# A change to a kernel

A Trainium2 kernel in Tile for eight cores. Each change is traced through the code before it is run; then its result is given, and at the end why.

## The inputs

From the reference program:

~~~python
D_MODEL = 2048
BATCH = 1
SEQ = 256
DEPTH = 2
N_MIXERS = 2
N_A_LAYERS = (DEPTH + 1) // 2
N_B_LAYERS = DEPTH // 2
DA_HEAD_DIM = 128
DA_HEADS = D_MODEL // (2 * DA_HEAD_DIM)
SW_HEAD_DIM = 64
SW_HEADS = D_MODEL // SW_HEAD_DIM
SW_KV_HEADS = SW_HEADS // 8
SW_GROUP = SW_HEADS // SW_KV_HEADS
SW_QKV_WIDTH = (SW_HEADS + 2 * SW_KV_HEADS) * SW_HEAD_DIM
WINDOW = 128
Q_BLOCK = 128
D_FF = 4 * D_MODEL
ROPE_THETA = 10000.0
LN_EPS = 1e-5
ALPHA = (2 * DEPTH) ** 0.25
BETA = (8 * DEPTH) ** -0.25
N_MOD = 6
kernel_name = "hybrid_diffattn_swa_sink_deepnorm_adaln"
_drawn_inputs = setup_float32
def setup_float32(seed: int = 0) -> dict:
    key = jax.random.key(0)
    ks = jax.random.split(key, 24)
    f32 = jnp.float32
    def nrm(k, shape, s):
        return jax.random.normal(k, shape, f32) * s
    D = D_MODEL
    return {
        "x": nrm(ks[0], (BATCH, SEQ, D), 1.0),
        "c": nrm(ks[1], (BATCH, D), 1.0),
        "w_ada": nrm(ks[2], (DEPTH, D, N_MOD * D), 0.2 * D ** -0.5),
        "b_ada": nrm(ks[3], (DEPTH, N_MOD * D), 0.02),
        "ln_mix_g": 1.0 + nrm(ks[4], (DEPTH, D), 0.02),
        "ln_mix_b": nrm(ks[5], (DEPTH, D), 0.02),
        "ln_mlp_g": 1.0 + nrm(ks[6], (DEPTH, D), 0.02),
        "ln_mlp_b": nrm(ks[7], (DEPTH, D), 0.02),
        "w_up": nrm(ks[8], (DEPTH, D, D_FF), D ** -0.5),
        "w_down": nrm(ks[9], (DEPTH, D_FF, D), BETA * D_FF ** -0.5),
        "a_w_qkv": nrm(ks[10], (N_A_LAYERS, D, 3 * D), D ** -0.5),
        "a_w_o": nrm(ks[11], (N_A_LAYERS, D, D), BETA * D ** -0.5),
        "a_lambda_q1": nrm(ks[12], (N_A_LAYERS, DA_HEAD_DIM), 0.1),
        "a_lambda_k1": nrm(ks[13], (N_A_LAYERS, DA_HEAD_DIM), 0.1),
        "a_lambda_q2": nrm(ks[14], (N_A_LAYERS, DA_HEAD_DIM), 0.1),
        "a_lambda_k2": nrm(ks[15], (N_A_LAYERS, DA_HEAD_DIM), 0.1),
        "a_subln_g": 1.0 + nrm(ks[16], (N_A_LAYERS, 2 * DA_HEAD_DIM), 0.02),
        "b_w_qkv": nrm(ks[17], (N_B_LAYERS, D, SW_QKV_WIDTH), D ** -0.5),
        "b_b_qkv": nrm(ks[18], (N_B_LAYERS, SW_QKV_WIDTH), 0.02),
        "b_sinks": nrm(ks[19], (N_B_LAYERS, SW_HEADS), 0.5),
        "b_w_o": nrm(ks[20], (N_B_LAYERS, D, D), BETA * D ** -0.5),
        "b_b_o": nrm(ks[21], (N_B_LAYERS, D), 0.02),
    }
def setup_float32(seed=0):
    import zlib
    import numpy as np
    out = dict(_drawn_inputs(seed))
    spreads = {}
    factors = {'a_lambda_q2': 3.091,
     'a_lambda_k2': 3.1,
     'a_subln_g': 22.42,
     'b_b_qkv': 7.227,
     'b_sinks': 8.0,
     'b_b_o': 3.819}
    for name, (base, spread) in spreads.items():
        noise = np.random.default_rng([zlib.crc32(name.encode()), seed]).standard_normal(out[name].shape)
        drawn = base * np.exp(spread * noise) if base else spread * noise
        out[name] = __import__('jax').numpy.asarray(drawn.astype(out[name].dtype))
    for name, factor in factors.items():
        out[name] = (out[name] * factor).astype(out[name].dtype)
    return out
def setup_inputs():
    return {k: jnp.asarray(v).astype(jnp.bfloat16) for k, v in setup_float32(0).items()}
~~~

## The kernel

This version passes the check below. Parts that the changes do not touch are left out, as marked.

~~~python
import math
import numpy as np
import ml_dtypes
from concourse import mybir, bass
F32 = mybir.dt.float32
BF = mybir.dt.bfloat16
ALU = mybir.AluOpType
ACT = mybir.ActivationFunctionType
AX = mybir.AxisListType.X
EPS = 1e-5
ALPHA = 4.0 ** 0.25
D = 2048
NEG = -1e30
GROUPS = [list(range(8))]
E8 = ("core_a", "core_b", "hbm")
def input_shard_spec():
    col3 = (None, None, E8)
    return {
        "w_up": col3,
        "w_down": (None, E8, None),
        "a_w_o": col3,
        "b_w_o": col3,
        "ln_mix_g": (None, E8),
        "ln_mix_b": (None, E8),
        "b_b_o": (None, E8),
        "b_sinks": (None, E8),
    }
def _tables():
    t = np.arange(256, dtype=np.float64)
    def rope(dim):
        inv = 1.0 / (10000.0 ** (np.arange(0, dim, 2, dtype=np.float64) / dim))
        ang = inv[:, None] * t[None, :]
        c, s = np.cos(ang), np.sin(ang)
        return np.concatenate([c, c], 0), np.concatenate([-s, s], 0)
    ca, sa = rope(128)
    cb, sb = rope(64)
    cb, sb = np.tile(cb, (2, 1)), np.tile(sb, (2, 1))
# ... lines 38 to 43 left out
    dup = np.zeros((128, 128))
    dup[i % 64, i] = 1
    duprot = np.zeros((128, 128))
# ... lines 47 to 53 left out
    return np.concatenate(
        [ident, perm_a, prev, causal, ca, sa, perm_b, dup, duprot, cb / 8, sb / 8, grp, sel], 1
    ).astype(ml_dtypes.bfloat16)
def kernel(tc, ins, outs):
# ... lines 58 to 61 left out
    NA, NB = 1024, 1920
    NSEM = 40
    SYNC = mybir.DependencyInfo(mybir.DependencyClass.Sync, mybir.DependencyReason.DATA)
    sp = nc.sync.partition_id()
    ap_ = nc.scalar.partition_id()
    with (
# ... lines 68 to 73 left out
        tc.psum_pool(name="mm", bufs=4) as pm,
        tc.psum_pool(name="ax", bufs=2) as px,
        tc.psum_pool(name="sc", bufs=2) as psc,
        tc.manual_schedule(engines={mybir.EngineType.PE, mybir.EngineType.Pool, mybir.EngineType.DVE, mybir.EngineType.Activation, mybir.EngineType.SP}),
    ):
        crow = cp.tile([16, 128], BF, name="crow")
        nc.scalar.dma_start(out=crow[:], in_=ins["c"][0].rearrange("(k p) -> k p", p=128))
        cst = cp.tile([128, NB], BF, name="cst")
        csu = cp.tile([128, 256], BF, name="csu")
        nc.scalar.dma_start(out=cst[:, 0:128], in_=table[:, 0:128])
        rowa = cp.tile([12, 256], BF, name="rowa")
        nc.scalar.dma_start(out=rowa[:], in_=ins["b_ada"][:, :].rearrange("l (s n) -> (l s) n", s=6)[:, bass.ds(ap_ * 256, 256)])
        nc.scalar.preload_act_table(ACT.Silu)
        xo = cp.tile([128, 2, 256], BF, name="xo")
        nc.sync.dma_start(out=xo[:], in_=x_in[0][:, bass.ds(sp * 256, 256)].rearrange("(h p) d -> p h d", p=128))
        rowb = cp.tile([8, 256], BF, name="rowb")
        rowc = cp.tile([6, 256], BF, name="rowc")
        nc.vector.memset(rowc[:], 0.0)
        row8 = cp.tile([8, 2, 256], BF, name="row8")
        sink = cp.tile([128, 4], BF, name="sink")
        bq = ins["b_b_qkv"][0]
        def small_loads_b():
            for n, nm in enumerate(("a_lambda_q1", "a_lambda_k1", "a_lambda_q2", "a_lambda_k2")):
                nc.gpsimd.dma_start(out=rowb[n // 2:1 + n // 2, 128 * (n % 2):128 * (n % 2) + 128], in_=ins[nm][:, :])
            nc.gpsimd.dma_start(out=rowb[2:3, :], in_=ins["a_subln_g"][:, :])
            for n, nm in enumerate(("ln_mix_g", "ln_mix_b")):
                nc.gpsimd.dma_start(out=rowb[3 + 2 * n:5 + 2 * n, :], in_=ins[nm][:, :])
            nc.gpsimd.dma_start(out=rowb[7:8, :], in_=ins["b_b_o"][:, :])
        def small_loads_c():
            gp = nc.gpsimd.partition_id()
            for n, nm in enumerate(("ln_mlp_g", "ln_mlp_b")):
                nc.gpsimd.dma_start(out=rowc[2 * n:2 + 2 * n, :], in_=ins[nm][:, bass.ds(gp * 256, 256)])
                nc.gpsimd.dma_start(out=row8[:, n, :], in_=ins[nm][1].rearrange("(c n) -> c n", c=8))
            nc.gpsimd.dma_start(out=rowc[4:5, :], in_=bq[bass.ds(gp * 256, 256)].unsqueeze(0))
            nc.gpsimd.dma_start(out=rowc[5:6, 0:64], in_=bq[bass.ds((gp // 2) * 64 + 2048, 64)].unsqueeze(0))
            nc.gpsimd.dma_start(out=rowc[5:6, 64:128], in_=bq[bass.ds((gp // 2) * 64 + 2304, 64)].unsqueeze(0))
            nc.gpsimd.dma_start(out=sink[:], in_=ins["b_sinks"][0].partition_broadcast(128))
        queue = []
        WINDOW = 5
        units = {}
        def throttled(i):
            if len(queue) >= WINDOW:
                tc.add_manual_dep(i.ins, queue[-WINDOW].ins.name, SYNC, reason="throttle")
            queue.append(i)
        W = {}
        def load(srcs, shape, key):
            t = wp.tile([128, 4096], BF, name="wt", tag="w")
            v = t[:].rearrange("p (a b) -> p a b", b=shape)
            part = 1024 // shape
            for a0 in range(4):
                for n, (s, c0, c1) in enumerate(srcs):
                    sl = slice(a0 * part, a0 * part + part)
                    i = nc.sync.dma_start(out=v[:, sl, c0:c1], in_=s[:, sl, :])
                    throttled(i)
                    if n == 0:
                        units[key + (a0,)] = i
            W[key] = v
        def kview(w):
            return w.rearrange("(k p) n -> p k n", p=128)
        def load_ada(l, s):
            v = kview(ins["w_ada"][l])
            load([(v[:, :, bass.ds(sp * 256 + 2048 * s, 256)], 0, 256)], 256, ("ada", l, s))
# ... lines 136 to 139 left out
        def load_mlp_up(l):
            v = kview(ins["w_up"][l])
            for n in range(4):
                load([(v[:, :, 256 * n:256 * n + 256], 0, 256)], 256, ("up", l, n))
        def load_mlp_down(l):
            v = kview(ins["w_down"][l])
            for n in range(4):
                load([(v[:, :, 512 * n:512 * n + 512], 0, 512)], 512, ("dn", l, n))
# ... lines 148 to 178 left out
        perm_b = cst[:, 1024:1152]
        dup = cst[:, 1152:1280]
        duprot = cst[:, 1280:1408]
        tCB, tSB = cst[:, 1408:1664], cst[:, 1664:1920]
        warm = cp.tile([128, 4], F32, name="warm")
        nc.vector.memset(warm[:], 0.0)
        ones = cp.tile([128, 128], BF, name="ones")
        nc.vector.memset(ones[:], 1.0)
        onesd = cp.tile([128, 2], BF, name="onesd")
        nc.vector.memset(onesd[:], 1.0 / D)
        epst = cp.tile([128, 1], F32, name="epst")
        nc.vector.memset(epst[:], EPS)
        pc = px.tile([128, 1024], BF, name="pc", tag="ax")
        nc.tensor.transpose(pc[:, 0:16], crow[:], ident[0:16, 0:16])
        cact = cp.tile([128, 16], BF, name="cact")
        nc.scalar.activation(cact[:], pc[:, 0:16], ACT.Silu)
        nc.scalar.preload_act_table_set("natural_log_exp_and_others")
        xT = cp.tile([128, 2, 2, 128], BF, name="xT")
        p = pm.tile([128, 2, 2, 128], BF, name="ptx", tag="mm")
# ... lines 198 to 201 left out
        pt = px.tile([128, 1024], BF, name="pt", tag="ax")
        for j in range(2):
            nc.tensor.transpose(pt[:, 12 * j:12 * j + 12], rowa[:, 128 * j:128 * j + 128], ident[0:12, 0:12])
        cola = cp.tile([128, 2, 12], F32, name="cola")
        nc.vector.tensor_copy(cola[:].rearrange("p a b -> p (a b)"), pt[:, 0:24])
        def ada_b(l, s):
            return cola[:, :, 6 * l + s]
        mod = {}
        def ada(l, s):
            ada_mm(l, s)()
        def ada_mm(l, s):
            w = W["ada", l, s]
            p = px.tile([128, 512], F32, name="pada", tag="ax")
            for j in range(2):
                for k in range(16):
                    nc.tensor.matmul(p[:, j:j + 1], w[:, k, 128 * j:128 * j + 128], cact[:, k:k + 1], start=(k == 0), stop=(k == 15))
            def finish():
                m = cp.tile([128, 2], F32, name=f"mod{l}{s}")
                if s in (1, 2, 4, 5):
                    nc.vector.scalar_tensor_tensor(m[:], p[:, 0:2], 1.0, ada_b(l, s), ALU.add, ALU.add)
                else:
                    nc.vector.tensor_tensor(m[:], p[:, 0:2], ada_b(l, s), ALU.add)
                mod[l, s] = m
            return finish
        HOLDS = [
            (("qkv0", 1, 0), ("h", 0, 1)),
# ... lines 228 to 236 left out
        def dest(shape, name, dt=BF):
            return cp.tile(shape, dt, name=name)
        shared = {}
        distinct = []
        for h in range(2):
            bo = dest([128, 8, 256], f"bo{h}")
            wd = 264 if h == 0 else 260
            bu = dest([128, 8, wd], f"bu{h}")
            br = dest([128, 8, 64], f"br{h}")
# ... lines 246 to 257 left out
        with tc.collective(replica_groups=GROUPS, shared_outs=[t[:] for t in distinct], sems=NSEM) as cc:
            sems = list(cc.sems)
            def send(key, src, **kw):
                d = shared[key]
                s = sems.pop()
                cc.remote_dma_broadcast_einops(d, src, remote_sem=s, **kw)
                cc.wait_inc(s, 16, acquire=[d])
            AG = dict(repeat="R p f -> S p R f")
            A2A = dict(rearrange="R p S f -> S p R f")
            send("warm", warm[:], **AG)
            small_loads_b()
            ev = {}
            ada(0, 1)
            ada(0, 0)
            for h in range(2):
                pay = payp.tile([128, 264], BF, name="payh", tag=f"pay{h}")
                for j in range(2):
                    ev["h", 0, h] = nc.vector.tensor_scalar(pay[:, 128 * j:128 * j + 128], xT[:, h, j, :], mod[0, 1][:, j:j + 1], mod[0, 0][:, j:j + 1], ALU.mult, ALU.add)
                send(("h", 0, h), pay[:, 0:256], **AG)
            load_rest()
            small_loads_c()
            def columns(rows, n, name):
                pt = px.tile([128, 1024], BF, name="pt" + name, tag="ax")
                for j in range(2):
                    nc.tensor.transpose(pt[:, n * j:n * j + n], rows[:, 128 * j:128 * j + 128], ident[0:n, 0:n])
                c = cp.tile([128, 2, n], F32, name="col" + name)
                nc.vector.tensor_copy(c[:].rearrange("p a b -> p (a b)"), pt[:, 0:2 * n])
                return c
            colb = columns(rowb, 8, "b")
            mix_g, mix_b = [[colb[:, :, 3 + 2 * n + l] for l in range(2)] for n in range(2)]
            bo_col = colb[:, :, 7]
            lam_init = 0.8 - 0.6 * math.exp(-0.3 * 0)
            lpf = cp.tile([128, 2], F32, name="lpf")
            onesf = cp.tile([128, 128], F32, name="onesf")
            nc.vector.memset(onesf[:], 1.0)
            nc.vector.tensor_tensor(lpf[:], colb[:, 0, 0:2], colb[:, 1, 0:2], ALU.mult)
            pl = px.tile([128, 512], F32, name="pl", tag="ax")
            nc.tensor.matmul(pl[:, 0:2], onesf[:], lpf[:], start=True, stop=True)
            lex = cp.tile([128, 2], F32, name="lex")
            nc.scalar.activation(lex[:], pl[:, 0:2], ACT.Exp)
            nlam = cp.tile([128, 1], F32, name="nlam")
            nc.vector.tensor_scalar(nlam[:], lex[:, 1:2], lex[:, 0:1], lam_init, ALU.subtract, ALU.subtract)
            gsub = cp.tile([128, 2], F32, name="gsub")
# ... lines 301 to 303 left out
            k0 = cp.tile([128, 2, 256], BF, name="k0")
            scale_a = 128 ** -0.5
            rot0 = {}
            def qkv0(h):
                d = shared["h", 0, h]
                for m in range(2):
                    qs = tp.tile([128, 2, 128], BF, name="qs", tag="qs", bufs=4)
                    p = pm.tile([128, 2, 128], F32, name="pqk", tag="mm")
                    for n in range(2):
                        for k in range(16):
                            nc.tensor.matmul(p[:, n, :], W["qkv0", m][:, k, 128 * n:128 * n + 128], d[:, k // 2, (k % 2) * 128:(k % 2) * 128 + 128], start=(k == 0), stop=(k == 15))
                    nc.scalar.activation(qs[:], p[:], ACT.Copy, scale=scale_a if m == 0 else 1.0)
                    rot0[h, m] = qs
                    yield
                pv = pm.tile([128, 512], F32, name="pv", tag="mm")
                for k in range(16):
                    nc.tensor.matmul(pv[:, 0:256], d[:, k // 2, (k % 2) * 128:(k % 2) * 128 + 128], W["qkv0", 2][:, k, :], start=(k == 0), stop=(k == 15))
                vt = cp.tile([128, 256], BF, name=f"vt{h}")
                nc.scalar.copy(vt[:], pv[:, 0:256])
                vtok[h] = vt
                yield
            def rope0(h, m):
                hs = slice(h * 128, h * 128 + 128)
                qs = rot0[h, m]
                pr = pm.tile([128, 2, 128], F32, name="prot", tag="mm")
                nc.tensor.matmul(pr[:], perm_a, qs[:], start=True, stop=True)
                t1 = tp.tile([128, 2, 128], BF, name="t1", tag=f"t1{m}")
                t2 = tp.tile([128, 2, 128], BF, name="t2", tag=f"t2{m}")
                nc.vector.tensor_tensor(t1[:], qs[:], tCA[:, hs].unsqueeze(1).to_broadcast([128, 2, 128]), ALU.mult)
                nc.vector.tensor_tensor(t2[:], pr[:], tSA[:, hs].unsqueeze(1).to_broadcast([128, 2, 128]), ALU.mult)
                if m == 0:
                    qk[h] = (t1, t2)
                else:
                    nc.vector.tensor_tensor(k0[:, :, hs], t1[:], t2[:], ALU.add)
            def attn0(h):
                nk = h + 1
                ks = slice(0, 128 * nk)
                s = psc.tile([128, 2, 256], F32, name="s", tag="s")
                for c in range(2):
                    for n in range(2):
                        nc.tensor.matmul(s[:, c, ks], qk[h][n][:, c, :], k0[:, c, ks], start=(n == 0), stop=False)
                    nc.tensor.matmul(s[:, c, h * 128:h * 128 + 128], ident, causal, start=False, stop=True)
                mx = tp.tile([128, 2], F32, name="mx")
                nc.vector.tensor_reduce(mx[:], s[:, 0:2, ks], AX, ALU.max, negate=True)
                e = tp.tile([128, 2, 256], BF, name="e", tag="e")
                sm = tp.tile([128, 2], F32, name="sm")
# ... lines 350 to 352 left out
                rc = tp.tile([128, 3], F32, name="rc")
                nc.vector.reciprocal(rc[:, 0:2], sm[:])
                nc.vector.tensor_scalar(rc[:, 2:3], rc[:, 1:2], nlam[:], None, ALU.mult)
                a = tp.tile([128, 256], BF, name="a")
                nc.vector.tensor_scalar(a[:, ks], e[:, 0, ks], rc[:, 0:1], None, ALU.mult)
                nc.vector.scalar_tensor_tensor(a[:, ks], e[:, 1, ks], rc[:, 2:3], a[:, ks], ALU.mult, ALU.add)
                pt_ = px.tile([128, 1024], BF, name="pat", tag="ax")
                for b in range(nk):
                    nc.tensor.transpose(pt_[:, b * 128:b * 128 + 128], a[:, b * 128:b * 128 + 128], ident)
                aT = tp.tile([128, 256], BF, name="aT")
                nc.vector.tensor_copy(aT[:, ks], pt_[:, ks])
                yield
                po = pm.tile([128, 512], F32, name="po", tag="mm")
                for b in range(nk):
                    nc.tensor.matmul(po[:, 0:256], aT[:, b * 128:b * 128 + 128], vtok[b][:], start=(b == 0), stop=(b == nk - 1))
                sq = tp.tile([128, 256], BF, name="sq")
                rs = tp.tile([128, 1], F32, name="rs")
                nc.scalar.activation(sq[:], po[:, 0:256], ACT.Square, scale=1.0 / 16.0, accum_out=rs[:])
                nc.scalar.activation(rs[:], rs[:], ACT.Ln, bias=epst[:])
                nc.scalar.activation(rs[:], rs[:], ACT.Exp, scale=-0.5)
                on = tp.tile([128, 256], BF, name="on")
                nc.scalar.activation(on[:], po[:, 0:256], ACT.Copy, scale=rs[:])
                yield
                pt_ = px.tile([128, 1024], BF, name="pot", tag="ax")
                o = tp.tile([128, 2, 128], BF, name="o")
                for j in range(2):
                    nc.tensor.transpose(pt_[:, j * 128:j * 128 + 128], on[:, j * 128:j * 128 + 128], ident)
                for j in range(2):
                    ev["o", 0, h] = nc.vector.tensor_scalar(o[:, j, :], pt_[:, j * 128:j * 128 + 128], gsub[:, j:j + 1], None, ALU.mult)
                send(("o", 0, h), o[:].rearrange("p a b -> p (a b)"), **AG)
                yield
            spare = []
            def heat(n):
                if not spare:
                    spare.append(psc.tile([128, 2, 256], F32, name="s", tag="s"))
                for _ in range(n):
                    nc.tensor.matmul(spare[0][:].rearrange("p a b -> p (a b)"), ident, cst[:, 512:1024], start=True, stop=True)
            k1 = cp.tile([128, 2, 256], BF, name="k1")
            ck = cp.tile([128, 2, 256], BF, name="ck")
            sk = cp.tile([128, 2, 256], BF, name="sk")
            ab_q = cp.tile([128, 3, 2], F32, name="abq")
            def zeros1():
                for h in range(2):
                    v1[h] = cp.tile([128, 2, 128], BF, name=f"vd{h}")
                    nc.gpsimd.memset(v1[h][:], 0.0)
                for t in (ck, sk):
                    nc.gpsimd.memset(t[:], 0.0)
            def tables1():
                for t, src in ((ck, tCB), (sk, tSB)):
                    nc.vector.tensor_scalar(t[0:64, 0, :], src[0:64], 8.0, None, ALU.mult)
                    nc.vector.tensor_scalar(t[64:128, 1, :], src[64:128], 8.0, None, ALU.mult)
            def qkv1(h):
                hs = slice(h * 128, h * 128 + 128)
                wd = 130 if h == 0 else 128
                d = shared["v", 0, h][:, :, 0:2 * wd].rearrange("p r (j t) -> p r j t", j=2)
                q1[h] = [None, None]
                def project(n):
                    p = pm.tile([128, 130], F32, name="pq1", tag="mm")
                    w = W["q1",] if n < 2 else W["kv1",]
                    c0 = 128 * n if n < 2 else 0
                    for k in range(16):
                        nc.tensor.matmul(p[:, 0:wd], w[:, k, c0:c0 + 128], d[:, k // 2, k % 2, 0:wd], start=(k == 0), stop=(k == 15))
                    return p
                def centre(n, p):
                    if h == 0:
                        nc.vector.tensor_tensor(ab_q[:, n, :], p[:, 128:130], abq_bias[:, n, :], ALU.add)
                    t = tp.tile([128, 128], F32, name=f"tq{n}", tag=("tup", "rup", "tq")[n])
                    nc.vector.scalar_tensor_tensor(t[:], st["v", 0, h][:, 0:128], ab_q[:, n, 0:1], p[:, 0:128], ALU.mult, ALU.subtract)
                    return t
                def normalize(n, t):
                    nc.vector.tensor_tensor(t[:], t[:], st["v", 0, h][:, 128:256], ALU.mult)
                    qs = tp.tile([128, 128], BF, name=f"qs1{n}")
                    nc.scalar.activation(qs[:], t[:], ACT.Identity, bias=ab_q[:, n, 1:2], scale=-1.0)
                    return qs
                def rope_q(n, qs):
                    pr = px.tile([128, 128], F32, name="prq", tag="ax")
                    nc.tensor.matmul(pr[:], perm_b, qs[:], start=True, stop=True)
                    t1 = tp.tile([128, 128], BF, name="t11", tag=f"t1{n}")
                    t2 = tp.tile([128, 128], BF, name="t21", tag=f"t2{n}")
                    nc.vector.tensor_tensor(t1[:], qs[:], tCB[:, hs], ALU.mult)
                    nc.vector.tensor_tensor(t2[:], pr[:], tSB[:, hs], ALU.mult)
                    q1[h][n] = (t1, t2)
                p2 = project(2)
                yield
                p0 = project(0)
                yield
                p1 = project(1)
                yield
                tk, t0 = centre(2, p2), centre(0, p0)
                kv = normalize(2, tk)
                qs0 = normalize(0, t0)
                yield
                pr = px.tile([128, 2, 128], F32, name="prk", tag="ax")
                nc.tensor.matmul(pr[:, 0, :], dup, kv[:], start=True, stop=True)
                nc.tensor.matmul(pr[:, 1, :], duprot, kv[:], start=True, stop=True)
                t3 = tp.tile([128, 2, 128], BF, name="t31")
                t4 = tp.tile([128, 2, 128], BF, name="t41")
                nc.vector.tensor_tensor(t3[:], pr[:, 0:1, :].to_broadcast([128, 2, 128]), ck[:, :, hs], ALU.mult)
                nc.vector.tensor_tensor(t4[:], pr[:, 1:2, :].to_broadcast([128, 2, 128]), sk[:, :, hs], ALU.mult)
                rope_q(0, qs0)
                nc.vector.tensor_tensor(k1[:, :, hs], t3[:], t4[:], ALU.add)
                yield
                qs1 = normalize(1, centre(1, p1))
                yield
                rope_q(1, qs1)
                pvt = px.tile([128, 1024], BF, name="pvt", tag="ax")
                nc.tensor.transpose(pvt[:, 0:128], kv[:], ident)
                yield
                for n in range(2):
                    nc.scalar.copy(v1[h][:, n, 64 * n:64 * n + 64], pvt[:, 64:128])
                yield
            def attn1(h):
                nk = h + 1
                ks = slice(0, 128 * nk)
                pairs = []
                for m in range(2):
                    s = spare.pop() if spare else psc.tile([128, 2, 256], F32, name="s", tag="s")
                    nm = tp.tile([128, 2], F32, name=f"nm{m}")
                    e = tp.tile([128, 2, 256], BF, name=f"e1{m}", tag=f"e{m}")
                    sm = tp.tile([128, 2], F32, name=f"sm{m}")
                    es = tp.tile([128, 2], F32, name=f"es{m}")
                    c = slice(2 * m, 2 * m + 2)
                    for n in range(2):
                        for i in range(2):
                            nc.tensor.matmul(s[:, n, ks], q1[h][m][i][:], k1[:, n, ks], start=(i == 0), stop=False)
                        nc.tensor.matmul(s[:, n, ks], ident, wmask if h else causal, start=False, stop=True)
                    nc.vector.tensor_reduce(nm[:], s[:, :, ks], AX, ALU.max, negate=True)
                    nc.vector.tensor_tensor(nm[:], nm[:], nsink[:, c], ALU.min)
                    nc.vector.tensor_tensor(es[:], nm[:], sinkf[:, c], ALU.add)
                    for n in range(2):
                        nc.scalar.activation(e[:, n, ks], s[:, n, ks], ACT.Exp, bias=nm[:, n:n + 1], accum_out=sm[:, n:n + 1])
                    nc.scalar.activation(es[:], es[:], ACT.Exp)
                    pairs.append((e, sm, es))
                    if m == 0:
                        yield
                yield
                pTs = []
                for m in range(2):
                    e, sm, es = pairs[m]
                    nc.vector.tensor_tensor(sm[:], sm[:], es[:], ALU.add)
                    nc.vector.reciprocal(sm[:], sm[:])
                    nc.vector.tensor_scalar(e[:, 0, ks], e[:, 0, ks], sm[:, 0:1], None, ALU.mult)
                    if m == 0:
                        nc.vector.tensor_scalar(e[:, 1, ks], e[:, 1, ks], sm[:, 1:2], None, ALU.mult)
                    else:
                        nc.scalar.activation(e[:, 1, ks], e[:, 1, ks], ACT.Copy, scale=sm[:, 1:2])
                for m in range(2):
                    e, sm, es = pairs[m]
                    pt_ = px.tile([128, 2, 2, 128], BF, name="pat1", tag="ax")
                    for n in range(2):
                        for b in range(nk):
                            nc.tensor.transpose(pt_[:, b, n, :], e[:, n, b * 128:b * 128 + 128], ident)
                    pT = tp.tile([128, 2, 2, 128], BF, name=f"pT{m}")
                    nc.scalar.copy(pT[:, 0:nk], pt_[:, 0:nk])
                    pTs.append(pT)
                    if m == 0:
                        yield
                yield
                o = tp.tile([128, 2, 128], BF, name="o")
                for m in range(2):
                    po = pm.tile([128, 128], F32, name="po1", tag="mm")
                    for n in range(2):
                        for b in range(nk):
                            nc.tensor.matmul(po[:], v1[b][:, n, :], pTs[m][:, b, n, :], start=(n == 0 and b == 0), stop=(n == 1 and b == nk - 1))
                    ev["o", 1, h] = nc.vector.tensor_copy(o[:, m, :], po[:])
                send(("o", 1, h), o[:].rearrange("p a b -> p (a b)"), **AG)
                yield
            def small(shape, name):
                return cp.tile(shape, F32, name=name)
            aff = {}
            def affine(kind, l, g, b, gate, ml, s_sc, s_sh):
                ab = cp.tile([128, 2, 2], BF, name=f"ab{kind}{l}")
                nc.vector.tensor_tensor(ab[:, :, 0], g, mod[ml, s_sc][:], ALU.mult)
                af = small([128, 2], f"af{kind}{l}")
                nc.vector.tensor_copy(af[:], ab[:, :, 0])
                ag = small([128, 2], f"ag{kind}{l}")
                nc.vector.tensor_tensor(ag[:], af[:], gate, ALU.mult)
                aff[kind, l] = (ab, af, ag, gate)
                for h in range(2):
                    ares(kind, l, h)
                def shift():
                    t = small([128, 2], f"abt{kind}{l}")
                    nc.vector.tensor_tensor(t[:], b, mod[ml, s_sc][:], ALU.mult)
                    nc.vector.tensor_tensor(ab[:, :, 1], t[:], mod[ml, s_sh][:], ALU.add)
                if (ml, s_sh) in mod:
                    shift()
                return shift
            ar = {}
            def ares(kind, l, h):
                if (kind, l) not in aff or (kind, l, h) not in res or (kind, l, h) in ar:
                    return
                t = zp.tile([128, 2, 128], F32, name="ares")
                for j in range(2):
                    nc.scalar.activation(t[:, j, :], res[kind, l, h][:, j, :], ACT.Copy, scale=aff[kind, l][1][:, j:j + 1])
                ar[kind, l, h] = t
            def push(kind, l, h, y):
                ab, af, ag, gate = aff[kind, l]
                wd = 130 if h == 0 else 128
                whole = payp.tile([128, 264], BF, name="pay", tag=f"pay{h}")[:, 0:2 * wd + 4]
                pay = whole[:, 0:2 * wd].rearrange("p (a b) -> p a b", a=2)
                zt = zp.tile([128, 2, 128], BF, name="z")
                zz = tp.tile([128, 2, 128], BF, name="zz")
                for j in range(2):
                    nc.vector.scalar_tensor_tensor(zt[:, j, :], y[:, j, 0:128], gate[:, j:j + 1], res[kind, l, h][:, j, :], ALU.mult, ALU.add)
                nc.scalar.activation(zz[:], zt[:], ACT.Square)
                for j in range(2):
                    nc.vector.scalar_tensor_tensor(pay[:, j, 0:128], y[:, j, 0:128], ag[:, j:j + 1], ar[kind, l, h][:, j, :], ALU.mult, ALU.add)
                z[kind, l, h] = zt
                yield
                if h == 0:
                    nc.vector.tensor_copy(pay[:, :, 128:130], ab[:])
                ps = px.tile([128, 512], F32, name="pst", tag="ax")
# ... lines 565 to 568 left out
                nc.vector.tensor_copy(hi, ps[:, 0:2])
                ev[kind, l, h] = nc.vector.tensor_tensor(whole[:, 2 * wd + 2:2 * wd + 4], ps[:, 0:2], hi, ALU.subtract)
                send((kind, l, h), whole, **AG)
                yield
            def rstd_of(mean, name):
                nv = tp.tile([128, 1], F32, name="nv" + name)
                nc.vector.tensor_scalar(nv[:], mean[:, 0:1], mean[:, 0:1], mean[:, 1:2], ALU.mult, ALU.subtract)
                rs = tp.tile([128, 1], F32, name="rs" + name)
                nc.scalar.activation(rs[:], nv[:], ACT.Ln, bias=epst[:], scale=-1.0)
                nc.scalar.activation(rs[:], rs[:], ACT.Exp, scale=-0.5)
                return rs
            def stats(kind, l, h):
                d = shared["s" + kind, l, h]
                ss = tp.tile([128, 2], F32, name="ss")
                nc.vector.tensor_reduce(ss[:], d.rearrange("p r (a f) -> p f r a", a=2), mybir.AxisListType.XY, ALU.add)
                rs = rstd_of(ss, "t")
                dg = tp.tile([128, 3, 128], BF, name="dg")
                nc.vector.tensor_scalar(dg[:, 0, :], ident, ss[:, 0:1], None, ALU.mult)
                yield
                nc.vector.tensor_scalar(dg[:, 1, :], ident, rs[:], None, ALU.mult)
                nc.vector.scalar_tensor_tensor(dg[:, 2, :], ident, rs[:], dg[:, 1, :], ALU.mult, ALU.subtract)
                yield
                ps = px.tile([128, 512], F32, name="pst2", tag="ax")
                nc.tensor.matmul(ps[:, 0:256], ones[:], dg[:, 0:2, :], start=True, stop=False)
                nc.tensor.matmul(ps[:, 128:256], ones[:], dg[:, 2, :], start=False, stop=True)
                t = zp.tile([128, 256], F32, name="st")
                nc.scalar.copy(t[:], ps[:, 0:256])
                st[kind, l, h] = t
                yield
            def residual(kind, l, h, nkey, ga, ba):
                s_ = st[kind, l, h]
                t = tp.tile([128, 2, 128], F32, name="rt", tag="rt")
                r = rp.tile([128, 2, 128], F32, name="res", tag="res")
                nc.vector.tensor_tensor(t[:], z[kind, l, h][:], s_[:, 0:128].unsqueeze(1).to_broadcast([128, 2, 128]), ALU.subtract)
                nc.vector.tensor_tensor(t[:], t[:], s_[:, 128:256].unsqueeze(1).to_broadcast([128, 2, 128]), ALU.mult)
                for j in range(2):
                    nc.scalar.activation(r[:, j, :], t[:, j, :], ACT.Identity, bias=ba[:, j:j + 1], scale=ga[:, j:j + 1])
                res[nkey + (h,)] = r
                ares(*nkey, h)
            def scaled(tag, src, m, add=None):
                r = small([128, 2], f"scl{tag}")
                if add is None:
                    nc.vector.tensor_scalar(r[:], src, m, None, ALU.mult)
                else:
                    nc.vector.scalar_tensor_tensor(r[:], src, m, add, ALU.mult, ALU.add)
                return r
            def wo(l, h):
                d = shared["o", l, h].rearrange("p r (j t) -> p r j t", j=2)
                p = pm.tile([128, 2, 256], F32, name="pwo", tag="mm")
                for j in range(2):
                    for k in range(16):
                        nc.tensor.matmul(p[:, j, 0:128], W["wo", l][:, k, j * 128:j * 128 + 128], d[:, k // 2, k % 2, :], start=(k == 0), stop=(k == 15))
                    yield
                yield from push("u", l, h, p)
            def up(l, h, lag=1):
                wd = 130 if h == 0 else 128
                d = shared["u", l, h][:, :, 0:2 * wd].rearrange("p r (j t) -> p r j t", j=2)
                if h == 0:
                    hid[l] = cp.tile([128, 8, 256], BF, name="hid")
                    ab_up[l] = small([128, 8, 2], f"abup{l}")
                s_ = t = None
                def finish(n, t):
                    nc.vector.tensor_tensor(t[:], t[:], s_[:, 128:256], ALU.mult)
                    r = tp.tile([128, 128], F32, name="rup")
                    nc.scalar.activation(r[:], t[:], ACT.Relu, bias=ab_up[l][:, n, 1:2], scale=-1.0)
                    nc.scalar.activation(hid[l][:, n, h * 128:h * 128 + 128], r[:], ACT.Square)
                ps, ts = {}, {}
                def evac(n):
                    if h == 0:
                        nc.vector.tensor_copy(ab_up[l][:, n, :], ps[n][:, 128:130])
                    if n:
                        finish(n - 1, ts[n - 1])
                    ts[n] = tp.tile([128, 128], F32, name="tup")
                    nc.vector.scalar_tensor_tensor(ts[n][:], s_[:, 0:128], ab_up[l][:, n, 0:1], ps[n][:, 0:128], ALU.mult, ALU.subtract)
                    if n == 7:
                        finish(7, ts[7])
                for n in range(8):
                    w = W["up", l, n // 2]
                    c0 = (n % 2) * 128
                    ps[n] = p = pm.tile([128, 512], F32, name="pup", tag="mm")
                    for k in range(16):
                        nc.tensor.matmul(p[:, 0:wd], w[:, k, c0:c0 + 128], d[:, k // 2, k % 2, 0:wd], start=(k == 0), stop=(k == 15))
                    if n > lag - 1:
                        s_ = st["u", l, h]
                        for m in range(lag + 1) if n == lag else (n,):
                            evac(m)
                    yield
            def down0(h):
                src = cp.tile([128, 8, 256], BF, name=f"dsrc{h}")
                for g in range(4):
                    w = W["dn", 0, g]
                    for f in range(4):
                        if f % 2 == 0:
                            p = pm.tile([128, 2, 128], F32, name="pdn", tag="mm")
                        for k in range(8):
                            nc.tensor.matmul(p[:, f % 2, :], w[:, k, f * 128:f * 128 + 128], hid[0][:, k, h * 128:h * 128 + 128], start=(k == 0), stop=(k == 7))
                        if f % 2:
                            dst = src[:, 2 * g + f // 2, :]
                            s_ = p[:].rearrange("p a b -> p (a b)")
                            if f // 2:
                                ev["r", 0, h] = nc.vector.tensor_copy(dst, s_)
                            else:
                                nc.scalar.copy(dst, s_)
                            if (g, f) == (3, 3):
                                send(("r", 0, h), src[:], **A2A)
                            yield
            def fold0(h):
                d = shared["r", 0, h]
                p = pm.tile([128, 2, 128], F32, name="pfold", tag="mm")
                for r in range(8):
                    nc.tensor.matmul(p[:].rearrange("p a b -> p (a b)"), ident, d[:, r, :], start=(r == 0), stop=(r == 7))
                yield
                yield from push("v", 0, h, p)
            def resend(h):
                r = res["t", 1, h]
                src = cp.tile([128, 8, 2, 2, 16], BF, name=f"rsrc{h}")
                for j in range(2):
                    v = r[:, j, :].rearrange("p (s t) -> p s t", s=8)
                    nc.vector.tensor_copy(src[:, :, 0, j, :], v)
                    nc.vector.tensor_tensor(src[:, :, 1, j, :], v, src[:, :, 0, j, :], ALU.subtract)
                send(("res", 1, h), src[:].rearrange("p s a j t -> p s (a j t)"), **A2A)
            def down1(h):
                whole = cp.tile([128, 2, 8, 16, 8], BF, name=f"dsrc{h}")
                order = [(q // 2, q % 2) if h == 0 else (q % 8, q // 8) for q in range(16)]
                ps = {}
                def evac(q):
                    c, half = order[q]
                    dst = whole[:, half, :, :, c]
                    s_ = ps[q][:].rearrange("p (s t) -> p s t", s=8)
                    gt = xgate[:, c, half:half + 1]
                    if q % 2:
                        nc.vector.tensor_scalar(dst, s_, gt, None, ALU.mult)
                    else:
                        nc.scalar.activation(dst, s_, ACT.Copy, scale=gt)
                    if c == 7:
                        send(("r", 2, h, half), whole[:, half].rearrange("p s t c -> p s (t c)"), **A2A)
                for q in range(16):
# ... lines 706 to 709 left out
                    ps[q] = p = pm.tile([128, 128], F32, name="pdl", tag="mm")
# ... lines 711 to 714 left out
                    if h == 0:
# ... lines 716 to 718 left out
                        if q == 15:
                            evac(14)
                            evac(15)
                    else:
                        evac(q - 1)
                        evac(q)
                    yield
            grow = cp.tile([128, 2, 256], F32, name="grow")
            def rows1():
                pr = pm.tile([128, 512], F32, name="prow", tag="mm")
                nc.tensor.matmul(pr[:], sel8, row8[:].rearrange("p a b -> p (a b)"), start=True, stop=True)
                nc.scalar.copy(grow[:].rearrange("p a b -> p (a b)"), pr[:])
                nc.vector.tensor_copy(grpf[:], csu[:, 0:128])
            sel8 = csu[0:8, 128:256]
            grpf = small([128, 128], "grpf")
            def tail(h):
                dr = shared["res", 1, h].rearrange("p c (a j t) -> p a j t c", a=2, j=2)
                rst = tp.tile([128, 2, 2, 128], BF, name="rst")
                nc.vector.tensor_copy(rst[:].rearrange("p a j (t c) -> p (a j) t c", c=8), dr.rearrange("p a j t c -> p (a j) t c"))
                ps, sps = [], []
                for j in range(2):
                    d = shared["r", 2, h, j]
                    p = pm.tile([128, 128], F32, name="pfl", tag="mm")
# ... lines 742 to 745 left out
                    sp_ = tp.tile([128, 2], F32, name=f"sfp{j}")
                    junk = tp.tile([128, 128], BF, name="junk")
                    nc.scalar.activation(junk[:], p[:], ACT.Square, accum_out=sp_[:, 1:2])
                    nc.vector.tensor_reduce(sp_[:, 0:1], p[:], AX, ALU.add)
                    ps.append(p)
                    sps.append(sp_)
                    yield
                pg = px.tile([128, 512], F32, name="pg", tag="ax")
                for j in range(2):
                    nc.tensor.matmul(pg[:, 0:2], grpf[:], sps[j][:], start=(j == 0), stop=(j == 1))
                mean = tp.tile([128, 2], F32, name="meanf")
                nc.vector.tensor_copy(mean[:], pg[:, 0:2])
                rs = rstd_of(mean, "f")
                t = tp.tile([128, 2, 128], F32, name="tf")
                fo = tp.tile([128, 256], BF, name="fo")
                for j in range(2):
                    nc.vector.scalar_tensor_tensor(t[:, j, :], ps[j][:], mean[:, 0:1], grow[:, 0, 128 * j:128 * j + 128], ALU.subtract, ALU.mult)
                nc.vector.scalar_tensor_tensor(fo[:], t[:].rearrange("p a b -> p (a b)"), rs[:], grow[:, 1, :], ALU.mult, ALU.add)
                send(("f", 1, h), fo[:], **AG)
                nc.sync.dma_start(out=out[0][h * 128:h * 128 + 128, :].flatten().rearrange("(r p n) -> p r n", r=8, n=256), in_=shared["f", 1, h])
                yield
            def go(g, n=99):
                for _ in range(n):
                    if next(g, g) is g:
                        break
            qa, qb, aa, ab_ = qkv0(0), qkv0(1), attn0(0), attn0(1)
            go(qa, 1)
            go(qb, 1)
            go(qa, 1)
            rope0(0, 0)
            rope0(0, 1)
            go(qb, 1)
            go(qa)
            go(aa, 1)
            rope0(1, 0)
            go(qb)
            go(aa, 1)
            rope0(1, 1)
            go(aa, 1)
            go(ab_, 1)
            go(aa)
            ada(0, 2)
            go(ab_, 1)
            go(ab_, 1)
            for h in range(2):
                res["u", 0, h] = rp.tile([128, 2, 128], F32, name="res", tag="res")
                nc.vector.tensor_scalar(res["u", 0, h][:], xT[:, h], ALPHA, None, ALU.mult)
            ada(0, 4)
            go(ab_)
            ada(0, 3)
            affine("u", 0, mix_g[0], mix_b[0], mod[0, 2], 0, 4, 3)
            wa, wb = wo(0, 0), wo(0, 1)
            go(wa, 3)
            go(wa)
            go(wb)
            colc = columns(rowc, 6, "c")
            mlp_g, mlp_b = [[colc[:, :, 2 * n + l] for l in range(2)] for n in range(2)]
            abq_bias = cp.tile([128, 3, 2], F32, name="abqb")
# ... lines 804 to 806 left out
            nsink = cp.tile([128, 4], F32, name="nsink")
            nc.vector.tensor_scalar(nsink[:], sink[:], -1.0, None, ALU.mult)
            sinkf = cp.tile([128, 4], F32, name="sinkf")
            nc.vector.tensor_copy(sinkf[:], sink[:])
            ga0 = scaled("a", mix_g[0], ALPHA)
            ba0 = scaled("b", mix_b[0], ALPHA)
            ua, ub = up(0, 0), up(0, 1)
            sa, sb = stats("u", 0, 0), stats("u", 0, 1)
            go(ua, 1)
            go(sa)
            go(ua, 5)
            go(sb, 2)
            go(ua)
            go(ub, 1)
            go(sb)
            go(ub, 2)
            residual("u", 0, 0, ("v", 0), ga0, ba0)
            go(ub, 3)
            da, db = down0(0), down0(1)
            zeros1()
            go(da, 4)
            go(ub)
            tables1()
            go(da)
            ada(0, 5)
            go(db, 2)
            ada(1, 1)
            shift0 = affine("v", 0, mlp_g[0], mlp_b[0], mod[0, 5], 1, 1, 0)
            fa, fb = fold0(0), fold0(1)
            go(fa, 2)
            ada(1, 0)
            shift0()
            go(fa)
            go(db, 1)
            residual("u", 0, 1, ("v", 0), ga0, ba0)
            go(db, 1)
            qa, qb = qkv1(0), qkv1(1)
            aa, ab_ = attn1(0), attn1(1)
            sa, sb = stats("v", 0, 0), stats("v", 0, 1)
            go(sa, 2)
            go(qa, 2)
            go(sa)
            go(qa, 2)
            go(db, 2)
            go(qa, 1)
            go(db, 1)
            go(qa, 1)
            go(aa, 1)
            go(qa, 1)
            go(aa, 1)
            go(db)
            go(qa)
            mod12 = ada_mm(1, 2)
            go(aa)
            wa, wb = wo(1, 0), wo(1, 1)
            mod14 = ada_mm(1, 4)
            mod12()
            ga1 = scaled("a1", mlp_g[0], ALPHA)
            gb = small([128, 2], "gbo")
            nc.vector.tensor_tensor(gb[:], mod[1, 2][:], bo_col, ALU.mult)
            ba1 = scaled("b1", mlp_b[0], ALPHA, gb[:])
            residual("v", 0, 0, ("u", 1), ga1, ba1)
            go(fb, 1)
            mod14()
            shift1 = affine("u", 1, mix_g[1], mix_b[1], mod[1, 2], 1, 4, 3)
            go(fb)
            go(wa, 2)
            mod13 = ada_mm(1, 3)
            go(wa, 1)
            mod13()
            shift1()
            go(wa)
            go(qb, 2)
            go(sb, 2)
            go(qb, 1)
            go(sb)
            go(qb, 3)
            go(ab_, 1)
            go(qb)
            ua, ub = up(1, 0), up(1, 1)
            sa, sb = stats("u", 1, 0), stats("u", 1, 1)
            heat(4)
            go(ab_, 1)
            go(ua, 1)
            go(sa, 2)
            heat(6)
            go(ab_, 1)
            go(sa)
            go(ua, 1)
            go(ab_, 1)
            go(ua, 2)
            go(ab_)
            residual("v", 0, 1, ("u", 1), ga1, ba1)
            ga2 = scaled("a2", mix_g[1], ALPHA)
            ba2 = scaled("b2", mix_b[1], ALPHA)
            go(ua, 3)
            heat(3)
            go(wb, 3)
            go(ua, 1)
            go(wb)
            ada(1, 5)
            send("gate", mod[1, 5][:], **AG)
            rows1()
            da, db = down1(0), down1(1)
            ta, tb = tail(0), tail(1)
            residual("u", 1, 0, ("t", 1), ga2, ba2)
            resend(0)
            go(da, 1)
            go(sb, 2)
            go(ub, 1)
            go(sb)
            go(ub)
            go(da, 3)
            residual("u", 1, 1, ("t", 1), ga2, ba2)
            resend(1)
            go(da)
            go(db, 2)
            go(ta, 1)
            go(db, 1)
            go(ta, 1)
            go(db, 1)
            go(ta, 1)
            go(db, 2)
            go(tb, 1)
            go(db)
            go(ta)
            go(tb)
            for unit, event in HOLDS:
                tc.add_manual_dep(units[unit].ins, ev[event].ins.name, SYNC, reason="hold")
~~~

## The check

Each version is built for the chip and then run in the instruction-level simulator with its race detector on. The run must end, and the outputs must be finite and agree with the reference within bounds. A version can fail by a data race, a semaphore race, a deadlock, NaN or inf, wrong values, a read of memory that it has not written, or a refusal by the build. The simulator fills memory that was never written with NaN and refuses most reads of bytes that still belong to an earlier tile. Tile gives a tile its slot at its first write; tiles of one tag take their slots in the order in which the code first writes them, while other ready work may be reordered; a deadlock over slots is found when the kernel is built.

## Change 1, to the kernel above

~~~diff
--- before.py
+++ after.py
@@ -432,26 +432,44 @@
                     nc.vector.tensor_tensor(t1[:], qs[:], tCB[:, hs], ALU.mult)
                     nc.vector.tensor_tensor(t2[:], pr[:], tSB[:, hs], ALU.mult)
                     q1[h][n] = (t1, t2)
+                def rope_k(kv):
+                    pr = px.tile([128, 2, 128], F32, name="prk", tag="ax")
+                    nc.tensor.matmul(pr[:, 0, :], dup, kv[:], start=True, stop=True)
+                    nc.tensor.matmul(pr[:, 1, :], duprot, kv[:], start=True, stop=True)
+                    t3 = tp.tile([128, 2, 128], BF, name="t31")
+                    t4 = tp.tile([128, 2, 128], BF, name="t41")
+                    nc.vector.tensor_tensor(t3[:], pr[:, 0:1, :].to_broadcast([128, 2, 128]), ck[:, :, hs], ALU.mult)
+                    nc.vector.tensor_tensor(t4[:], pr[:, 1:2, :].to_broadcast([128, 2, 128]), sk[:, :, hs], ALU.mult)
+                    return t3, t4
+                def add_k(t3, t4):
+                    nc.vector.tensor_tensor(k1[:, :, hs], t3[:], t4[:], ALU.add)
                 p2 = project(2)
                 yield
-                p0 = project(0)
-                yield
-                p1 = project(1)
-                yield
-                tk, t0 = centre(2, p2), centre(0, p0)
-                kv = normalize(2, tk)
-                qs0 = normalize(0, t0)
-                yield
-                pr = px.tile([128, 2, 128], F32, name="prk", tag="ax")
-                nc.tensor.matmul(pr[:, 0, :], dup, kv[:], start=True, stop=True)
-                nc.tensor.matmul(pr[:, 1, :], duprot, kv[:], start=True, stop=True)
-                t3 = tp.tile([128, 2, 128], BF, name="t31")
-                t4 = tp.tile([128, 2, 128], BF, name="t41")
-                nc.vector.tensor_tensor(t3[:], pr[:, 0:1, :].to_broadcast([128, 2, 128]), ck[:, :, hs], ALU.mult)
-                nc.vector.tensor_tensor(t4[:], pr[:, 1:2, :].to_broadcast([128, 2, 128]), sk[:, :, hs], ALU.mult)
-                rope_q(0, qs0)
-                nc.vector.tensor_tensor(k1[:, :, hs], t3[:], t4[:], ALU.add)
-                yield
+                if h == 0:
+                    kv = normalize(2, centre(2, p2))
+                    yield
+                    add_k(*rope_k(kv))
+                    yield
+                    p0 = project(0)
+                    yield
+                    p1 = project(1)
+                    yield
+                    qs0 = normalize(0, centre(0, p0))
+                    rope_q(0, qs0)
+                    yield
+                else:
+                    p0 = project(0)
+                    yield
+                    p1 = project(1)
+                    yield
+                    tk, t0 = centre(2, p2), centre(0, p0)
+                    kv = normalize(2, tk)
+                    qs0 = normalize(0, t0)
+                    yield
+                    tt = rope_k(kv)
+                    rope_q(0, qs0)
+                    add_k(*tt)
+                    yield
                 qs1 = normalize(1, centre(1, p1))
                 yield
                 rope_q(1, qs1)
@@ -514,7 +532,7 @@
                     for n in range(2):
                         for b in range(nk):
                             nc.tensor.matmul(po[:], v1[b][:, n, :], pTs[m][:, b, n, :], start=(n == 0 and b == 0), stop=(n == 1 and b == nk - 1))
-                    ev["o", 1, h] = nc.vector.tensor_copy(o[:, m, :], po[:])
+                    ev["o", 1, h] = nc.scalar.copy(o[:, m, :], po[:])
                 send(("o", 1, h), o[:].rearrange("p a b -> p (a b)"), **AG)
                 yield
             def small(shape, name):
@@ -839,71 +857,75 @@
             go(fa)
             go(db, 1)
             residual("u", 0, 1, ("v", 0), ga0, ba0)
-            go(db, 1)
+            go(db, 2)
             qa, qb = qkv1(0), qkv1(1)
             aa, ab_ = attn1(0), attn1(1)
             sa, sb = stats("v", 0, 0), stats("v", 0, 1)
             go(sa, 2)
-            go(qa, 2)
-            go(sa)
-            go(qa, 2)
-            go(db, 2)
             go(qa, 1)
             go(db, 1)
+            go(sa)
+            go(qa, 1)
+            go(db, 1)
+            go(qa, 1)
+            go(qa, 2)
+            go(db)
+            go(qa, 1)
             go(qa, 1)
             go(aa, 1)
             go(qa, 1)
             go(aa, 1)
-            go(db)
             go(qa)
             mod12 = ada_mm(1, 2)
+            go(aa, 1)
+            mod12()
             go(aa)
             wa, wb = wo(1, 0), wo(1, 1)
+            go(fb, 1)
+            go(fb, 1)
             mod14 = ada_mm(1, 4)
-            mod12()
+            go(fb)
             ga1 = scaled("a1", mlp_g[0], ALPHA)
             gb = small([128, 2], "gbo")
             nc.vector.tensor_tensor(gb[:], mod[1, 2][:], bo_col, ALU.mult)
             ba1 = scaled("b1", mlp_b[0], ALPHA, gb[:])
             residual("v", 0, 0, ("u", 1), ga1, ba1)
-            go(fb, 1)
             mod14()
             shift1 = affine("u", 1, mix_g[1], mix_b[1], mod[1, 2], 1, 4, 3)
-            go(fb)
+            heat(3)
             go(wa, 2)
             mod13 = ada_mm(1, 3)
             go(wa, 1)
             mod13()
             shift1()
             go(wa)
+            go(qb, 3)
+            go(sb, 2)
+            go(sb)
             go(qb, 2)
-            go(sb, 2)
-            go(qb, 1)
-            go(sb)
-            go(qb, 3)
-            go(ab_, 1)
-            go(qb)
             ua, ub = up(1, 0), up(1, 1)
             sa, sb = stats("u", 1, 0), stats("u", 1, 1)
-            heat(4)
+            go(ua, 1)
+            go(sa, 2)
+            go(ab_, 1)
+            go(qb, 1)
+            go(sa)
+            go(ua, 1)
+            go(qb)
             go(ab_, 1)
             go(ua, 1)
-            go(sa, 2)
-            heat(6)
             go(ab_, 1)
-            go(sa)
             go(ua, 1)
-            go(ab_, 1)
-            go(ua, 2)
             go(ab_)
             residual("v", 0, 1, ("u", 1), ga1, ba1)
             ga2 = scaled("a2", mix_g[1], ALPHA)
             ba2 = scaled("b2", mix_b[1], ALPHA)
             go(ua, 3)
+            heat(1)
+            go(wb, 3)
             heat(3)
-            go(wb, 3)
+            go(wb)
             go(ua, 1)
-            go(wb)
             ada(1, 5)
             send("gate", mod[1, 5][:], **AG)
             rows1()
~~~

### Trace

1. Hunks in order.
 - qkv1: `rope_k` and `add_k` become helpers (tag "ax" tile `prk`; `t31`, `t41`; `k1`). For h=0 the order becomes project(2), centre/normalize 2, K rope, project(0), project(1), Q0. For h=1 the old order stays.
 - attn1: `ev["o", 1, h]` and the `po` evacuation move from DVE to `nc.scalar.copy`.
 - Driver: `db`, `sa`, `qa`, `aa`, `mod12`, `fb`, `mod14`, `heat`, `qb`, `ua`, `ab_`, `wb` are re-interleaved. This touches PSUM tags "mm" (4 slots), "ax" (2), "s" (2) and the HOLDS events.

2. Yields of the new qkv1(0): p2 (1), kv (2), `add_k` (3), p0 (4), p1 (5), `rope_q(0)` (6), qs1 (7), `rope_q(1)` and `pvt` (8), v1 (9). Is `st["v", 0, 0]` set before yield 2? The driver runs `go(sa, 2)`, `go(qa, 1)`, `go(db, 1)`, `go(sa)`, `go(qa, 1)`. stats has three yields and `go(sa)` runs `st[kind, l, h] = t` before the second `go(qa, 1)`. Closed.

3. Does attn1(0) find its operands? After `go(qa, 1)`, `go(qa, 2)`, `go(db)`, `go(qa, 1)`, `go(qa, 1)`, qa stands at yield 7, so `q1[0][0]` (yield 6) and `k1[:, :, 0:128]` (yield 3) exist at the first `go(aa, 1)`. The next `go(qa, 1)` sets `q1[0][1]`, and the second `go(aa, 1)` reads it. `go(qa)` writes `v1[0]` before the final `go(aa)`. `ck` and `sk` are written by `zeros1()` and `tables1()` earlier. `ab_q[:, n, :]` is written in `centre` at h=0 for n=2, 0, 1, each before its own use and all before h=1. Closed.

4. down0(1) yields 8 times. Calls: `go(db, 2)`, `go(db, 1)`, `go(db, 2)`, `go(db, 1)`, `go(db, 1)` make 7, and `go(db)` runs the eighth, which sends ("r", 0, 1). The old calls 2, 1, 1, 2, 1, rest also finish it. `fold0(1)` is first advanced after that. Closed.

5. "mm" slots. Around qa: p2 is live across one `pdn`; then p0 and p1 across one `pdn`, three of four. Around qb: `go(qb, 3)` leaves p2, p0, p1. `go(qb, 2)` runs `centre(2, p2)` and `centre(0, p0)` and leaves p1. `go(ua, 1)` adds `pup` 0, and `go(qb, 1)` frees p1 through `centre(1, p1)`. The next `go(ua, 1)` allocates `pup` 1 and evacuates 0 and 1. The peak is three, with no slot waiting on a later reader.

6. "ax" slots, where a pending `pada` holds one of two.
 - `mod12 = ada_mm(1, 2)` follows `pvt`, already copied at yield 9. Then `go(aa, 1)` uses one `pat1`, copied by ACT. `mod12()` frees `pada` before `go(aa)` takes the next.
 - `mod14 = ada_mm(1, 4)` holds one while `go(fb)` takes `pst`, read by DVE before `mod14()`. That is two of two, and nothing else allocates there.
 - While `mod13` holds one, `go(wa, 1)` allocates no ax tile; `mod13()` comes before `pst`.
 - Yield 5 of qb uses `prk` and `prq`, both read on DVE at once. Later `prq` and `pvt` follow `pst2`, which `nc.scalar.copy` has read. Closed.

7. "sc" slots and `spare`. `heat(3)` allocates a tile after both tiles of attn1(0) have been read by their exps. attn1(1) m=0 pops it, m=1 finds `spare` empty and allocates the second. `heat(1)` allocates again behind the m=0 exps, and the last `heat(3)` reuses that tile. Does heat's stale data leak into scores? For h=1 `ks` is 0:256 and each n opens with `start=(i == 0)`. The Trainium skill's PSUM page says a first matmul clears the written bits and overwrites, and that matmuls complete in program order. The second n clears the bits after the first n's group is closed. Closed.

8. attn1(1) order: `go(qb, 3)`, `go(sb, 2)`, `go(sb)`, `go(qb, 2)` reach yield 5, so `q1[1][0]` and the second half of `k1` are written before the first `go(ab_, 1)`. The following `go(qb, 1)` and `go(qb)` write `q1[1][1]` and `v1[1]` before the second `go(ab_, 1)`. `sa, sb` are rebound only after the v stats are exhausted. Closed.

9. up(1, 0): the first evacuation at n=1 reads `st["u", 1, 0]`, and `go(sa)` precedes the second `go(ua, 1)`. Steps total 1+1+1+1+3+1 = 8, the last after `go(wb)`. `centre` shares "tup" and "rup" with up, but each tile's read by its `normalize` is issued before the next up tile of that tag. Closed.

10. fold0(1) moves ahead of `residual("v", 0, 0, ...)`. Its push needs `aff["v", 0]`, `res["v", 0, 1]` and `ar["v", 0, 1]`; `residual("u", 0, 1, ("v", 0), ...)` made the last two earlier, with aff already set. `ga1` and `ba1` need `mod[1, 2]`, set by the earlier `mod12()`. `affine("u", 1, ...)` follows `mod14()`, and `shift1()` still precedes the copy of `ab` in `go(wa)`. zp rotation: even with two "z" or "st" slots, u10 follows `residual("v", 0, 0)`, which is issued first. Closed.

11. The ACT evacuation: PSUM fp32 to SBUF bf16 is legal for ScalarE. The send of `o` follows both copies by data dependence. Can a remote u10 payload overwrite a receive buffer while v00 is still read? The aliasing lines are left out, but even if aliased, u10 needs o10 from every core. o10's PV matmuls follow all v00 projections on TensorE, and the DVE stats read feeds `st`, q and k, hence o10 through data. Losing DVE program order loses nothing here. v01 likewise needs r01 from all cores, after their u01 reads.

12. Sends, waits and holds. The send order remains r01, o10, v01, u10, o11, u11, gate, one semaphore each, so the count is unchanged. HOLDS is partly left out. Among weight readers the relative order of p2/q1, wo, ada, up is unchanged, except that two dn0 groups move earlier. o10 still precedes `ada_mm(1, 4)`, o11 still follows four ua steps, and v01 and u11 only move earlier against weight readers. No printed event moves behind a matmul that a held load must feed.

13. No fault is found. The riskiest new access is `pst` in `go(fb)` while `mod14` holds the other "ax" slot; `nc.vector.tensor_copy(hi, ps[:, 0:2])` and the subtraction after it come before `mod14()` and free it. The second is normalize at yield 2, closed by `go(sa)`. The remaining doubt is the hidden HOLDS and pool sizes. A pass is forecast.

Verdict before the run: it passes the check (chance of passing: 88 in 100).

### Result

The version passed the check.

## Why change 1 passed

A near version deadlocked:

~~~text
concourse.bass_interp.DeadlockException: Deadlock detected!
Tile pst_2141 (needed by I-2142, InstMatmult from kernel.py::585) is waiting for a slot of tag 'ax' of pool 'ax' (bufs=2); all of that tag's slots are held by pada_2029, pada_2108.
If the tiles on a line above must be live at the same time, raise bufs= for their tag or give some of them another tag.
Core 0, ins I-407, InstDMACopy from kernel.py::126 deadlocked waiting for instruction I-2265, InstTensorTensor from kernel.py::588 to complete in instruction I-407
Core 0, ins I-408, InstDMACopy from kernel.py::126 deadlocked waiting for instruction I-407, InstDMACopy from kernel.py::126 to start in instruction I-408
[cut]
~~~

From that version to this one:

~~~diff
--- before.py
+++ after.py
@@ -878,4 +878,6 @@
             go(qa)
             mod12 = ada_mm(1, 2)
+            go(aa, 1)
+            mod12()
             go(aa)
             wa, wb = wo(1, 0), wo(1, 1)
@@ -884,5 +886,4 @@
             mod14 = ada_mm(1, 4)
             go(fb)
-            mod12()
             ga1 = scaled("a1", mlp_g[0], ALPHA)
             gb = small([128, 2], "gbo")
~~~

The tightest place is the two-slot tag "ax", `tc.psum_pool(name="ax", bufs=2)`. A pending `ada_mm` keeps its `pada` until `finish` reads it on DVE.

In the near version neither `mod12()` nor `mod14()` ran before `go(fb)`. Both slots were therefore held, by the two tiles named `pada_2029` and `pada_2108`, and push's `pst_2141` found none. DVE is under `tc.manual_schedule`, so the read in `mod12()`, written after `go(fb)`, stood behind push's read `nc.vector.tensor_copy(hi, ps[:, 0:2])` of that same `pst`. Each needed the other. The load lines follow from this: I-407 waits on I-2265, likely the later event of a subsequent push, and I-408 waits on I-407.

This version inserts `go(aa, 1)` and `mod12()` before the remaining `go(aa)`. The third attn1 step needs one `pat1` beside the `pada`, making two. Then `mod12()` frees a slot, so at `go(fb)` only mod14's `pada` and `pst` are live, and push reads `pst` before `mod14()`.

The original kernel was protected differently: `mod12()` came right after `mod14 = ada_mm(1, 4)`, and `mod14()` came before the `go(fb)` that makes `pst`.

The deciding rule, two slots per tag and no release before the last read, comes from the code and the message. The near version has no built program, so nothing reaches a chip.

The trace in hindsight. The forecast was right. Step 6 decided it, by counting `pada`, `pat1` and `pst` against two slots; step 13 named the same place, and the near version's run confirms it.

Step 12 has two false statements. "v01 and u11 only move earlier": v01's event stays between mod14's matmuls and wo(1, 0), so only u11 moves. "two dn0 groups move earlier": of the eight down0 steps, 5, 6 and 7 move ahead of project(0), which is group 2 and half of group 3; step 8 still follows project(1). Step 10 has a false detail: `ga1 = scaled("a1", mlp_g[0], ALPHA)` does not read `mod[1, 2]`; only `gb`, and through it `ba1`, needs it. Its conclusion stands.

Step 11's buffer aliasing, step 10's zp sizes and step 12's HOLDS rest on left-out lines. The pass settles these for the simulator only; the chip was not run.

To carry over. When matmul issue and evacuation of a PSUM tile are split around other generator steps in a manually scheduled kernel, count the tag's live slots at each step between, and check that the freeing read does not sit behind a read of the tile waiting for that slot.
